# A change to a kernel

A Trainium2 kernel in raw Bass. Each change is traced through the code before it is run; then its result is given, and at the end why.

## The inputs

From the reference program:

~~~python
D_MODEL = 1024
BATCH = 1
SEQ = 1024
DEPTH = 1
DEC_BATCH = 1
DEC_SEQ = 256
PAST_LEN = 128
D_MIX = D_MODEL
HEAD_DIM = 64
D_ATTN = D_MIX // 2
N_HEADS = D_ATTN // HEAD_DIM
N_KV_HEADS = 2
Q_PER_KV = N_HEADS // N_KV_HEADS
D_KV = N_KV_HEADS * HEAD_DIM
D_CONV = D_MIX - D_ATTN
CONV_WIDTH = 31
CONV_PAD = CONV_WIDTH // 2
D_IN = D_ATTN + 2 * D_KV + 2 * D_CONV
N_EXPERTS = 16
CAPACITY_FACTOR = 2
D_EXPERT = D_MODEL
GRID_W = 64
ROPE_THETA = 10000.0
ROPE_AXIS_DIM = HEAD_DIM // 2
Q_BLOCK = 128
EPS = 1e-6
kernel_name = "hybrid_conformer_axialgqa_ec_moe_encoder"
_drawn_inputs = setup_inputs
def setup_inputs(seed: int = 0) -> dict:
    key = jax.random.key(seed)
    ks = jax.random.split(key, 24)
    f32 = jnp.float32
    nrm = lambda k, shape, sc: jax.random.normal(k, shape, f32) * sc
    D = D_MODEL
    return {
        "x_prompt": nrm(ks[0], (BATCH, SEQ, D), 1.0),
        "x_sample": nrm(ks[1], (DEC_BATCH, DEC_SEQ, D), 1.0),
        "c_prompt": nrm(ks[2], (BATCH, D), 1.0),
        "c_sample": nrm(ks[3], (DEC_BATCH, D), 1.0),
        "ada_w": nrm(ks[4], (DEPTH, D, 6 * D), 0.5 * D ** -0.5),
        "ada_b": nrm(ks[5], (DEPTH, 6 * D), 0.02),
        "norm_mix": 1.0 + nrm(ks[6], (DEPTH, D), 0.05),
        "w_in": nrm(ks[7], (DEPTH, D, D_IN), D ** -0.5),
        "q_norm": 1.0 + nrm(ks[8], (DEPTH, HEAD_DIM), 0.05),
        "k_norm": 1.0 + nrm(ks[9], (DEPTH, HEAD_DIM), 0.05),
        "conv_w": nrm(ks[10], (DEPTH, CONV_WIDTH, 1, D_CONV), CONV_WIDTH ** -0.5),
        "conv_b": nrm(ks[11], (DEPTH, D_CONV), 0.02),
        "conv_ln_g": 1.0 + nrm(ks[12], (DEPTH, D_CONV), 0.05),
        "conv_ln_b": nrm(ks[13], (DEPTH, D_CONV), 0.02),
        "w_out": nrm(ks[14], (DEPTH, D_MIX, D), D_MIX ** -0.5),
        "norm_ffn": 1.0 + nrm(ks[15], (DEPTH, D), 0.05),
        "w_router": nrm(ks[16], (DEPTH, D, N_EXPERTS), D ** -0.5),
        "w_gate": nrm(ks[17], (DEPTH, N_EXPERTS, D, D_EXPERT), D ** -0.5),
        "w_up": nrm(ks[18], (DEPTH, N_EXPERTS, D, D_EXPERT), D ** -0.5),
        "w_down": nrm(ks[19], (DEPTH, N_EXPERTS, D_EXPERT, D), D_EXPERT ** -0.5),
    }
def setup_inputs(seed=0):
    import zlib
    import numpy as np
    out = dict(_drawn_inputs(seed))
    spreads = {}
    factors = {'ada_b': 3.94,
     'norm_mix': 6.786,
     'q_norm': 8.0,
     'k_norm': 8.0,
     'conv_b': 8.0,
     'conv_ln_g': 7.046,
     'conv_ln_b': 8.0,
     'norm_ffn': 5.212}
    for name, (base, spread) in spreads.items():
        noise = np.random.default_rng([zlib.crc32(name.encode()), seed]).standard_normal(out[name].shape)
        drawn = base * np.exp(spread * noise) if base else spread * noise
        out[name] = __import__('jax').numpy.asarray(drawn.astype(out[name].dtype))
    for name, factor in factors.items():
        out[name] = (out[name] * factor).astype(out[name].dtype)
    return out
~~~

## The kernel

This version passes the check below. Parts that the changes do not touch are left out, as marked.

~~~python
from contextlib import ExitStack
import numpy as np
import concourse.bass as bass
from concourse import mybir
F32 = mybir.dt.float32
F32R = mybir.dt.float32r
U32 = mybir.dt.uint32
ACT = mybir.ActivationFunctionType
ALU = mybir.AluOpType
AX = mybir.AxisListType
P = 128
D = 1024
KC = D // P
SP_TOK, SS_TOK = 1024, 256
TOK = SP_TOK + SS_TOK
NT = TOK // P
NPAIR = NT // 2
HD = 64
NH = 8
NKV = 2
QPK = NH // NKV
DA = NH * HD
DKV = NKV * HD
DC = D - DA
CC = DC // P
TAPS = 31
# ... lines 27 to 35 left out
A_PROMPT = PAD
A_SAMPLE = PAD + SP_TOK + 2 * PAD
# ... lines 38 to 48 stand in the diff
ADA_SETS = ((SHIFT1, 4), (GATE1, 4), (SCALE2, 4))
ROW_C, ROW_NMIX, ROW_NFFN, ROW_CB, ROW_LG, ROW_LB, ROW_AB = 0, 16, 24, 32, 36, 40, 44
ROWS = ROW_AB + 48
def encoder_layer(nc, x_p, x_s, c_p, c_s, ada_w, ada_b, norm_mix, w_in, q_norm, k_norm, conv_w, conv_b,
# ... lines 53 to 58 left out
    Z1 = small + 16384
    Z2 = Z1 + 81920
    Z3 = Z2 + 93184
    at = {"small": small}
    def put(name, shape, dt, offset):
        return nc.alloc_sbuf_tensor_at(name, shape, dt, offset=offset)
# ... lines 65 to 71 left out
    ones = keep("ones", [P, P])
# ... lines 73 to 75 left out
    mod = keep("mod", [P, 6 * KC, 2])
    a1 = keep("a1", [P, KC, 2])
    a2 = keep("a2", [P, KC, 2])
    ss_x = keep("ss_x", [P, 2])
# ... lines 80 to 86 left out
    eps_col = keep("eps_col", [P, 1])
# ... lines 88 to 96 left out
    rope_c = put("rope_c", [P, 8, 2, HD], F32, at["small"])
    rope_s = put("rope_s", [P, 8, 2, HD], F32, at["small"] + 4096)
    gate1_row = put("gate1_row", [P, 2, D], F32, at["small"])
    assert at["small"] + 8192 <= Z1, at["small"] + 8192 - Z1
    x_in = put("x_in", [P, 2, D], F32, Z1)
    h_t = put("h_t", [P, 2, KC, 2 * P], F32, Z1 + 8192)
    w_in_sb = put("w_in_sb", [P, KC, D_IN], F32, Z1 + 24576)
    ada = [put(f"ada{k}", [P, 4 * ADA_BLOCK], F32, Z2 + 8192 * k if k < KC - 1 else Z1 + 8192) for k in range(KC)]
    rows = put("rows", [ROWS, P], F32, Z3)
    taps_row = put("taps_row", [TAPS, DC], F32, Z3 + 512)
    gains = put("gains", [P, 2, HD], F32, Z3 + 2560)
    ngains = put("ngains", [P, 2, HD], F32, Z3 + 3072)
    cos_sb = put("cos_sb", [P, 8, HD // 2], F32, Z1 + 16384)
    sin_sb = put("sin_sb", [P, 8, HD // 2], F32, Z1 + 17408)
    q_st = put("q_st", [P, NT, NH, P], F32R, Z2)
    k_hi = put("k_hi", [P, NKV, TOK], F32R, Z2 + 40960)
# ... lines 113 to 127 stand in the diff
    mix_t = put("mix_t", [P, CC, TOK], F32, Z1 + 57344)
# ... lines 129 to 137 stand in the diff
    h2_t = put("h2_t", [P, KC, 2 * P], F32, Z2 + 65536)
    w_hi = put("w_hi", [P, KC, D], F32R, Z2)
# ... lines 140 to 146 stand in the diff
    LOW2 = 32
    RANKED = LOW2 + NE
    aff_h = put("aff_h", [P, HT, 3, NE], F32, Z2 + 87040)
    aff_r = put("aff_r", [P, SS_TOK // P, NE], F32, Z2 + 87808)
    aff_p = put("aff_p", [RANKED, HALF], F32, Z1 + 77824)
# ... lines 152 to 187 left out
    with ExitStack() as ctx:
        two = [ctx.enter_context(nc.psum_tensor(f"banks{2 * i}", [P, 2, 512], F32)) for i in range(4)]
        def bank(k):
            return two[k // 2][:, k % 2, :]
# ... lines 192 to 200 left out
        x_loaded = sem("x_loaded")
# ... lines 202 to 214 left out
        tables_ready = sem("tables_ready")
        x_squared = sem("x_squared")
# ... lines 217 to 234 left out
        high_ready = sem("high_ready")
# ... lines 236 to 251 left out
        centred = sem("centred")
        squared = sem("squared")
        var_ready = sem("var_ready")
        root_ready = sem("root_ready")
        inv_ready = sem("inv_ready")
        scaled = sem("scaled")
        conv_out = sem("conv_out")
# ... lines 259 to 339 left out
                order(("x", p), 4)
        order(("q", NPAIR - 1, 0), 3)
# ... lines 342 to 347 stand in the diff
        def a_cols(p):
            return A_SAMPLE if group(p) else A_PROMPT + 2 * P * p
        def attention_phases():
            n = 0
            for t0, nt in ((0, SP_TOK // P), (SP_TOK // P, SS_TOK // P)):
# ... lines 353 to 364 left out
        def last_tile(i, l, first):
            j, t0, _, s0 = phases[i]
            if first:
# ... lines 368 to 378 stand in the diff
            for r, src, n in ((ROW_C, c_p[0], KC), (ROW_C + KC, c_s[0], KC), (ROW_NMIX, norm_mix[0], KC),
                              (ROW_NFFN, norm_ffn[0], KC), (ROW_CB, conv_b[0], CC), (ROW_LG, ln_g[0], CC),
                              (ROW_LB, ln_b[0], CC), (ROW_AB, ada_b[0], 6 * KC)):
                sp.dma_start(rows[r:r + n, :], src.rearrange("(k q) -> k q", q=P)).then_inc(rows_loaded, 16)
            sp.dma_start(taps_row[:, :], conv_w[0, :, 0, :]).then_inc(rows_loaded, 16)
            ada_view = ada_w[0].rearrange("(k q) n -> k q n", q=P)
            def ada_cols(s):
                c, n = ADA_SETS[s]
                return slice(P * c, P * c + ADA_BLOCK * n)
# ... lines 388 to 394 stand in the diff
                    sp.dma_start(sin_sb[:, :, :], rope_sin.rearrange("(t q) i -> q t i", q=P)).then_inc(gains_loaded, 16)
            w_view = w_in[0].rearrange("(k q) n -> q k n", q=P)
            sp.dma_start(w_in_sb[:, :, NQKV:], w_view[:, :, NQKV:]).then_inc(wu_loaded, 16)
            sp.dma_start(w_in_sb[:, :, 0:NQKV], w_view[:, :, 0:NQKV]).then_inc(wqkv_loaded, 16)
            for r, c in ((0, GATE1), (4, GATE2)):
                sp.dma_start(bias_rows[r:r + 4, :], ada_b[0, P * c:P * c + D].rearrange("(b n) -> b n", b=4)).then_inc(bias_rows_loaded, 16)
            sp.dma_start(router[:, :, :], w_router[0].rearrange("(k q) e -> q k e", q=P)).then_inc(router_loaded, 16)
# ... lines 402 to 408 stand in the diff
            for k in range(KC):
                if k == 2:
                    sp.wait_ge(qkv_ready, 2 * NT)
                sp.dma_start(ada2[k][:, :], ada_view[k, :, ada_cols(1)]).then_inc(ada_loaded[k // 2], 16)
            for k in range(KC):
                if k < KC - 1:
                    sp.wait_ge(ada_used, (KC - 1) + k + 1)
                else:
# ... lines 417 to 423 stand in the diff
            down_view = w_down[0].rearrange("e (k q) n -> e q k n", q=P)
            def load_gate_up(e, h, before=None):
                for i in range(KC // 2):
                    if before is not None:
                        sp.wait_ge(chunk_used, before + KC * h + 2 * i + 2)
                    pair = slice(2 * i, 2 * i + 2)
                    sp.dma_start(raw[h][:, pair, 0:D // 2], gate_view[e, h, :, pair, :]).then_inc(raw_loaded[2 * h + i // 2], 16)
                    sp.dma_start(raw[h][:, pair, D // 2:D], up_view[e, h, :, pair, :]).then_inc(raw_loaded[2 * h + i // 2], 16)
            def load_down(e, before=None):
                for i in range(KC // 2):
                    if before is not None:
                        sp.wait_ge(chunk_used, before + 2 * KC + 2 * i + 2)
                    pair = slice(2 * i, 2 * i + 2)
                    sp.dma_start(raw[2][:, pair, :], down_view[e, :, pair, :]).then_inc(raw_loaded[4 + i // 2], 16)
            for p in range(NPAIR):
                if p == 0:
                    sp.wait_ge(conv_out, 3 * CC)
                    sp.wait_ge(out_copied, STEPS + 1)
                else:
                    sp.wait_ge(x1_ready, 2 * p)
                sp.dma_start(x_again[:, :, :], x_rows(p)).then_inc(x_reloaded, 16)
                if p == NPAIR - 1:
                    sp.wait_ge(mix_ready, NT)
# ... lines 447 to 463 left out
        def _(pool):
            pool.memset(ident[:, :], 0.0).then_inc(ident_made, 1)
            pool.memset(ones[:, :], 1.0).then_inc(fills_made, 1)
            pool.memset(eps_col[:, :], EPS).then_inc(fills_made, 1)
# ... lines 468 to 471 left out
            pool.memset(a_t[:, :, 0:A_PROMPT], 0.0).then_inc(fills_made, 1)
            pool.memset(a_t[:, :, A_PROMPT + SP_TOK:A_SAMPLE], 0.0).then_inc(fills_made, 1)
            pool.memset(a_t[:, :, A_SAMPLE + SS_TOK:A_ROW], 0.0).then_inc(fills_made, 1)
# ... lines 475 to 484 left out
            pool.memset(v_one[:, :, :, HD:HD + 1], 1.0).then_inc(fills_made, 1)
            for q in range(NT):
# ... lines 487 to 489 left out
                    pool.wait_ge(rotated, q)
                pool.tensor_tensor(sq[:, :, :], qk[a][:, :, :], qk[a][:, :, :], ALU.mult).then_inc(sq_ready, 1)
# ... lines 492 to 498 stand in the diff
                        last = pool.tensor_tensor(out[:, h0:h0 + nh, :, b], even[:, h0:h0 + nh, :, 1 - b], t, ALU.mult)
                last.then_inc(rot2_ready, 1)
# ... lines 501 to 507 left out
            j0, t0, _, _ = phases[0]
# ... lines 509 to 522 left out
            for span in range(len(SPANS)):
                pool.wait_ge(conv_done[span], CC * TAPS)
# ... lines 525 to 545 left out
            def expert(e, more):
# ... lines 547 to 555 left out
                pool.indirect_dma_start(y_s_strips, bass.IndirectOffsetOnAxis(i_now[:, 3:4], axis=0), ye_s[:, :], None,
                                        compute_op=ALU.add).then_inc(scattered, 16)
                pool.wait_ge(y_p_ready, e + 2)
                pool.sem_inc(pool_steps, 1)
                pool.indirect_dma_start(y_p[0], bass.IndirectOffsetOnAxis(i_now[:, 2:3], axis=0), ye_p[:, :], None,
                                        compute_op=ALU.add).then_inc(scattered, 16)
# ... lines 562 to 567 left out
        def _(act):
# ... lines 569 to 581 left out
            def square_x(p):
                act.wait_ge(x_loaded, 16 * (p + 1))
# ... lines 584 to 592 stand in the diff
                n = turn_at["x", p] + i
                act.wait_ge(t_ready[n % 2], n // 2 + 1)
# ... lines 595 to 605 stand in the diff
                    src = bank(n % 2)[0:HD, :].rearrange("d (h q) -> d h q", h=4)
                    last = act.activation(q_st[0:HD, t, 4 * i:4 * i + 4, :], src, ACT.Copy)
                else:
                    src = bank(n % 2)[0:HD, 0:NKV * P].rearrange("d (j q) -> d j q", j=NKV)
                    act.activation(k_hi[0:HD, :, P * t:P * (t + 1)], src, ACT.Copy)
                    last = act.activation(k_hi[HD:P, :, P * t:P * (t + 1)], src, ACT.Copy)
                last.then_inc(high_ready, 1)
            def copies(p, a):
# ... lines 614 to 617 left out
                act.wait_ge(qkv_ready, 2 * q + 1)
# ... lines 619 to 625 stand in the diff
            def sigmoid(p, i):
# ... lines 627 to 630 left out
                act.activation(sig[:, n % 2, :], bank(2 + n % 2)[:, 256:512], ACT.Sigmoid).then_inc(sig_ready, 1)
# ... lines 632 to 661 left out
            def squares(s):
                for c in range(CC):
# ... lines 664 to 672 stand in the diff
                    act.activation(c_t[s][:, c, :], c_t[s][:, c, :], ACT.Silu, scale=cols[:, ROW_LG + c:ROW_LG + c + 1],
                                   bias=cols[:, ROW_LB + c:ROW_LB + c + 1]).then_inc(conv_out, 1)
# ... lines 675 to 686 stand in the diff
                act.activation(probs[:, h % 2, 0:P * nk], two[h % 2][:, :, :].rearrange("p b n -> p (b n)")[:, 0:P * nk], ACT.Exp,
                               bias=negmax[:, h:h + 1]).then_inc(probs_ready, 1)
# ... lines 689 to 700 left out
            def high_weights(k):
                act.wait_ge(w_out_loaded, 16)
                act.wait_ge(q_copied, SP_TOK // P * NKV * QPK)
                act.activation(w_hi[:, k, :], w_out_sb[:, k, :], ACT.Copy).then_inc(w_hi_ready, 1)
            def tile_high(q):
# ... lines 706 to 712 stand in the diff
            exponent(0, 0, phases[0][2])
            for i, (j, t0, nt, s0) in enumerate(phases):
                def soft(l, first, last):
                    n = (l + s0) * QPK
                    nxt_nk = nt if not last else phases[i + 1][2] if i + 1 < len(phases) else None
                    for h in range(QPK):
# ... lines 719 to 723 left out
                        if h == 2 and not (first and i == 0):
                            mix_out(*last_tile(i, l, first))
                if t0 == 0:
# ... lines 727 to 738 stand in the diff
                            high_weights(k)
                    if j == 1:
# ... lines 741 to 751 stand in the diff
                act.wait_ge(x1_ready, q + 1)
# ... lines 753 to 757 left out
                act.activation(xn2[:, a, :], x1[:, a, :], ACT.Square, accum_out=ss_x[:, 0:1]).then_inc(x1_squared, 1)
                act.wait_ge(x1_squared, q + 1)
                act.activation(rt_x[:, 0:1], ss_x[:, 0:1], ACT.Sqrt, scale=1.0 / D, bias=eps_col[:, :]).then_inc(x1_root, 1)
            def h2_out(p):
                if p:
                    act.wait_ge(logits_ready, p)
                for i in range(0, 4, 2):
                    n = 4 * p + i
                    act.wait_ge(t2_ready[n % 2], n // 2 + 1)
                    for c in range(2):
                        k = 2 * i + c
                        last = act.activation(h2_t[:, k, :], bank(4 + n % 2)[:, 256 * c:256 * (c + 1)], ACT.Identity,
                                              scale=a2[:, k, group(p):group(p) + 1],
                                              bias=mod[:, SHIFT2 + k, group(p):group(p) + 1])
# ... lines 772 to 796 left out
            def split_high(e, c):
                ph, k = c // KC, c % KC
                act.wait_ge(raw_loaded[c // 4], (32 if ph == 2 else 64) * (e + 1))
                act.wait_ge(chunk_used, STREAM * e + c + 1)
                act.activation(high[c % RING][:, :], raw[ph][:, k, :], ACT.Copy).then_inc(hi_ready, 1)
# ... lines 802 to 804 left out
            def silu_rows(e, h):
                act.wait_ge(chunk_used, RING + STREAM * e + KC * (h + 1))
                act.activation(hid[:, 512 * h:512 * h + 512], bank(2 * h), ACT.Silu).then_inc(sil_ready, 1)
# ... lines 808 to 813 left out
            def strips_x(e):
                act.wait_ge(xs_turned, e + 1)
                for k in range(KC):
                    last = act.activation(xs_t[:, k, :], bank(7)[:, CAP_S * k:CAP_S * (k + 1)], ACT.Identity,
                                          scale=a2[:, k, 1:2], bias=mod[:, SHIFT2 + k, 1:2])
# ... lines 819 to 822 left out
            act.wait_ge(mix_ready, NT)
# ... lines 824 to 835 left out
            def expert(e, more):
# ... lines 837 to 840 left out
                split_high(e, 15)
                silu_rows(e, 0)
                split_high(e, 16)
                split_high(e, 17)
# ... lines 845 to 855 stand in the diff
                if more:
# ... lines 857 to 867 left out
        def _(pe):
# ... lines 869 to 875 left out
            def mod_step(s, k, w, loaded):
                if s == 0 and k == 0:
                    pe.wait_ge(silu_ready, 1)
                if s and k == 0:
                    pe.wait_ge(rows_copied, s)
                pe.wait_ge(ada_loaded[k // 2], 32 * loaded)
                for j in range(ADA_SETS[s][1]):
                    last = pe.matmul(bank(2)[STRIP * j:STRIP * (j + 1), :], silu_pad[:, k, :], w[:, ADA_BLOCK * j:ADA_BLOCK * (j + 1)],
                                     start=(k == 0), stop=(k == KC - 1))
                last.then_inc(rows_ready if k == KC - 1 else ada_used, 1)
# ... lines 886 to 972 left out
            pe.wait_ge(qkv_copied, 2 * NT)
# ... lines 974 to 985 stand in the diff
                pe.matmul(out, ident[:, row:row + 1].to_broadcast([P, m]), mod_rows[:, c:c + n], start=True, stop=False)
                for i in range(n // 256):
                    last = pe.matmul(out[:, 256 * i:256 * (i + 1)], ident[0:8, bias_row + i:bias_row + i + 1].to_broadcast([8, m]),
                                     bias_rows[:, :], start=False, stop=(i == n // 256 - 1))
                return last
            def gate_row(n):
                g, half = n // 2, n % 2
                if n >= 2:
# ... lines 994 to 1000 stand in the diff
            for n in range(4):
                gate_row(n)
            for k in range(KC):
                mod_step(2, k, ada2[k], 3)
            pe.wait_ge(mod_ready, 2)
# ... lines 1006 to 1016 stand in the diff
                    pe.wait_ge(probs_ready, n - 1)
# ... lines 1018 to 1051 left out
            j0, t00, nt0, _ = phases[0]
            scores(0, 0, j0, t00, nt0, first=True)
            scores(1, 1, j0, t00, nt0, first=True)
            for i, (j, t0, nt, s0) in enumerate(phases):
# ... lines 1056 to 1072 left out
                if t0 == 0:
                    steps_of(pe, nt, attend)
# ... lines 1075 to 1090 stand in the diff
                    pe.wait_ge(mix_gated, q - 1)
                attn, conv = tile_parts(mix_lo, c_lo, q)
# ... lines 1093 to 1189 left out
            def gate_up(e, h, k):
                chunk(e, KC * h + k, x_hi[:, k, :], x_lo[:, k, :], 2 * h)
# ... lines 1192 to 1235 left out
            def expert(e, more):
# ... lines 1237 to 1246 left out
                gate_up(e, 1, 2)
                gate_up(e, 1, 3)
                turn_strips(e)
# ... lines 1250 to 1259 stand in the diff
                    pe.wait_ge(xs_scaled, e + 2)
                turn_hid(e, 1)
# ... lines 1262 to 1283 left out
        def _(dve):
# ... lines 1285 to 1292 left out
            for g in range(2):
# ... lines 1294 to 1299 left out
                for b in range(2):
                    dve.tensor_tensor(out_c[:, :, :, b], cos_sb[:, :, :], over_tiles(gain[:, :, b]), ALU.mult).then_inc(tables_ready, 1)
                dve.tensor_tensor(out_s[:, :, :, 0], sin_sb[:, :, :], over_tiles(ngain[:, :, 1]), ALU.mult).then_inc(tables_ready, 1)
                dve.tensor_tensor(out_s[:, :, :, 1], sin_sb[:, :, :], over_tiles(gain[:, :, 0]), ALU.mult).then_inc(tables_ready, 1)
            def norm_x(p):
                dve.wait_ge(x_root, p + 1)
                dve.reciprocal(rs_x[:, :], rt_x[:, :]).then_inc(x_recip, 1)
                dve.wait_ge(x_recip, p + 1)
                for a in range(2):
                    dve.tensor_scalar(x_in[:, a, :], x_in[:, a, :], rs_x[:, a:a + 1], None, ALU.mult).then_inc(x_normed, 1)
# ... lines 1310 to 1312 left out
            def mod_cols(s, turned=7):
                c0, nb = ADA_SETS[s]
                for j in range(nb):
                    c = c0 + 4 * j
                    bias = cols[:, ROW_AB + c:ROW_AB + c + 4].unsqueeze(2).to_broadcast([P, 4, 2])
# ... lines 1318 to 1322 left out
            def scale_of(out, norm_row, scale_col):
                gain = cols[:, norm_row:norm_row + KC].unsqueeze(2).to_broadcast([P, KC, 2])
                dve.scalar_tensor_tensor(out=out[:, :, :], in0=mod[:, scale_col:scale_col + KC, :], scalar=1.0, in1=gain,
                                         op0=ALU.add, op1=ALU.mult).then_inc(scale_ready, 1)
# ... lines 1327 to 1333 stand in the diff
                    k = 2 * i + c
                    last = dve.tensor_scalar(h_t[:, (p + 1) % 2, k, :], bank(n % 2)[:, 256 * c:256 * (c + 1)], a1[:, k, g:g + 1],
# ... lines 1336 to 1342 stand in the diff
                    src = bank(n % 2)[0:HD, :].rearrange("d (h q) -> d h q", h=4)
                    last = dve.tensor_tensor(q_st[HD:P, t, 4 * i:4 * i + 4, :], src,
                                             q_st[0:HD, t, 4 * i:4 * i + 4, :].bitcast(F32), ALU.subtract)
                else:
                    src = bank(n % 2)[0:HD, 0:NKV * P].rearrange("d (j q) -> d j q", j=NKV)
                    for lo in (0, HD):
# ... lines 1349 to 1351 left out
            def qk_norm(q):
                a = q % 2
                dve.wait_ge(sq_ready, q + 1)
                dve.tensor_reduce(ss_q[:, a, :], sq[:, :, :], AX.X, ALU.add).then_inc(sq_summed, 1)
                dve.wait_ge(q_root, q + 1)
                dve.reciprocal(rs_q[:, a, :], rt_q[:, a, :]).then_inc(q_recip, 1)
                dve.wait_ge(q_recip, q + 1)
                dve.tensor_tensor(qk[a][:, :, :], qk[a][:, :, :], rs_q[:, a, :].unsqueeze(2).to_broadcast([P, 10, HD]),
# ... lines 1360 to 1366 stand in the diff
                dve.tensor_tensor(qk[a][:, :, :], rot1[:, :, :], rot2[:, :, :], ALU.add).then_inc(rotated, 1)
# ... lines 1368 to 1374 stand in the diff
                if isinstance(k, int) and k == 0:
                    dve.tensor_scalar(c_t[s][:, c, :], a_t[:, c, o:o + n], taps[:, c, 0:1], cols[:, ROW_CB + c:ROW_CB + c + 1],
                                      ALU.mult, ALU.add).then_inc(conv_done[s], 1)
                else:
                    dve.wait_ge(conv_done[s], k * CC + (c + 1 - CC))
                    dve.scalar_tensor_tensor(out=c_t[s][:, c, :], in0=a_t[:, c, bass.ds(k + o, n)], scalar=taps[:, c, bass.ds(k, 1)],
                                             in1=c_t[s][:, c, :], op0=ALU.mult, op1=ALU.add).then_inc(conv_done[s], 1)
            def some_taps(s, first, last):
# ... lines 1383 to 1399 stand in the diff
                if p:
                    low_out(p - 1, 0, 0)
# ... lines 1402 to 1426 left out
                for i in range(3):
                    low_out(NPAIR - 1, a, i)
# ... lines 1429 to 1456 stand in the diff
            scale_of(a2, ROW_NFFN, SCALE2)
            def maximum(n, h, nk):
# ... lines 1459 to 1470 left out
            def divide(step):
                dve.wait_ge(weighed, step * QPK + 2 * QPK)
                o = bank(6)[:, 0:QPK * (HD + 1)].rearrange("q (h d) -> q h d", h=QPK)
                dve.reciprocal(rsum[:, :, :], o[:, :, HD:HD + 1]).then_inc(sums_inverted, 1)
                dve.wait_ge(sums_inverted, step + 1)
# ... lines 1476 to 1502 stand in the diff
                    step_taps(0)
                    maximum(n + 3, 3, nt)
# ... lines 1505 to 1511 left out
                    steps_of(dve, nt, between)
                elif j == 0:
# ... lines 1514 to 1524 stand in the diff
                    low_weights(7)
                    between(1, False, True)
# ... lines 1527 to 1529 left out
            def gate_mix(q):
# ... lines 1531 to 1536 left out
                dve.tensor_tensor(x1[:, a, :], two[a][:, :, :].rearrange("p b n -> p (b n)"), gate1_row[:, g, :], ALU.mult).then_inc(mix_gated, 1)
            def norm_x1(q):
                a = q % 2
                dve.wait_ge(x1_root, q + 1)
                dve.reciprocal(rs_x[:, 0:1], rt_x[:, 0:1]).then_inc(x1_recip, 1)
                dve.wait_ge(x1_recip, q + 1)
                dve.tensor_scalar(xn2[:, a, :], x1[:, a, :], rs_x[:, 0:1], None, ALU.mult).then_inc(xn2_ready, 1)
            def h2_out(p):
# ... lines 1545 to 1547 left out
                for i in range(1, 4, 2):
                    n = 4 * p + i
                    dve.wait_ge(t2_ready[n % 2], n // 2 + 1)
                    for c in range(2):
                        k = 2 * i + c
# ... lines 1553 to 1559 stand in the diff
            gate_mix(0)
# ... lines 1561 to 1574 left out
            def shift_logits(g, lg, v, m):
# ... lines 1576 to 1578 left out
                dve.tensor_tensor(v, lg, m.unsqueeze(len(m.shape)).to_broadcast(list(v.shape)), ALU.subtract).then_inc(router_shifted, 1)
            def affinities(g, v, m, inv):
                dve.wait_ge(router_exp, g + 1)
                dve.tensor_reduce(m, v, AX.X, ALU.add).then_inc(router_sum, 1)
                dve.wait_ge(router_sum, g + 1)
                dve.reciprocal(inv, m).then_inc(router_inv, 1)
# ... lines 1585 to 1758 left out
~~~

## The check

Each version is built for the chip and then run in the instruction-level simulator with its race detector on. The run must end, and the outputs must be finite and agree with the reference within bounds. A version can fail by a data race, a semaphore race, a deadlock, NaN or inf, wrong values, a read of memory that it has not written, or a refusal by the build. The simulator fills memory that was never written with NaN and refuses most reads of bytes that still belong to an earlier tile.

## Change 1, to the kernel above

~~~diff
--- before.py
+++ after.py
@@ -38,11 +38,9 @@
 A_LEN = A_SAMPLE + SS_TOK + PAD
 A_ROW = A_LEN + 4
 C_SAMPLE = SP_TOK + 2 * PAD
-SPANS = ((0, SP_TOK // 2), (SP_TOK // 2, SP_TOK // 2), (C_SAMPLE, SS_TOK))
-SPAN = SP_TOK // 2
+FIRST = 3 * P
+SPANS = ((C_SAMPLE, SS_TOK), (0, FIRST), (FIRST, SP_TOK - FIRST))
 PROMPT_TILES = SP_TOK // P
-STEP_TAPS = 2
-assert STEP_TAPS * 2 * PROMPT_TILES >= TAPS
 SHIFT1, SCALE1, GATE1, SHIFT2, SCALE2, GATE2 = (i * KC for i in range(6))
 ADA_BLOCK = 512
 STRIP = 32
@@ -113,15 +111,16 @@
     k_lo = put("k_lo", [P, NKV, TOK], F32R, Z2 + 51200)
     v_one = put("v_one", [P, NT, NKV, HD + 1], F32, Z2 + 61440)
     a_t = put("a_t", [P, CC, A_ROW], F32, Z2 + 71680)
-    junk = put("junk", [P, D], F32, Z3 + 4096)
-    qk = [put(f"qk{i}", [P, 10, HD], F32, Z3 + 8192 + 2560 * i) for i in range(2)]
-    sq = put("sq", [P, 10, HD], F32, Z3 + 13312)
+    junk = put("junk", [P, 2, 2, D], F32, Z1 + 8192)
+    qk = [put(f"qk{i}", [P, 10, HD], F32, Z3 + 10240 + 2560 * i) for i in range(2)]
+    sq = put("sq", [P, 10, HD], F32, Z3 + 15360)
     rot1 = sq
-    rot2 = put("rot2", [P, 10, HD], F32, Z3 + 15872)
-    sig = put("sig", [P, 2, 2 * P], F32, Z3 + 18432)
+    rot2 = put("rot2", [P, 10, HD], F32, Z3 + 17920)
+    sig = put("sig", [P, 2, 2 * P], F32, Z2 + 4096 * (SP_TOK // P - 2))
     ada2_at = [Z1, Z1 + 8192] + [Z1 + 32768 + 8192 * i for i in range(KC - 2)]
     ada2 = [put(f"ada2_{k}", [P, 4 * ADA_BLOCK], F32, ada2_at[k]) for k in range(KC)]
-    c_t = [put(f"c_t{i}", [P, CC, n], F32, Z3 + 8192 * i) for i, (_, n) in enumerate(SPANS)]
+    c_at = (Z3, Z3 + 4096, Z3 + 10240)
+    c_t = [put(f"c_t{i}", [P, CC, n], F32, c_at[i]) for i, (_, n) in enumerate(SPANS)]
     w_out_sb = put("w_out_sb", [P, KC, D], F32, Z1)
     probs = put("probs", [P, 2, SP_TOK], F32, Z1 + 32768)
     probs_t = put("probs_t", [P, KC, QPK, P], F32, Z1 + 40960)
@@ -129,9 +128,9 @@
     q_now = put("q_now", [P, 2, P], F32R, Z1 + 77824)
     out_rows = put("out_rows", [P, QPK, HD], F32, Z1 + 78848)
     rsum = put("rsum", [P, QPK, 1], F32, Z1 + 79872)
-    sq_c = [put(f"sq_c{i}", [P, CC, SPANS[i][1]], F32, o) for i, o in enumerate((Z1 + 16384, Z1 + 45056, Z2 + 88064))]
-    rt_c = [put(f"rt_c{i}", [P, SPANS[i][1]], F32, o) for i, o in enumerate((Z1 + 24576, Z1 + 53248, Z2 + 92160))]
-    rs_c = [put(f"rs_c{i}", [P, SPAN], F32, o) for i, o in enumerate((Z1 + 26624, Z1 + 55296))]
+    sq_c = [put(f"sq_c{i}", [P, CC, SPANS[i][1]], F32, o) for i, o in enumerate((Z1 + 16384, Z1 + 20480, Z1 + 40960))]
+    rt_c = [put(f"rt_c{i}", [P, SPANS[i][1]], F32, o) for i, o in enumerate((Z1 + 26624, Z1 + 27648, Z1 + 51200))]
+    rs_c = [put(f"rs_c{i}", [P, SPANS[i][1]], F32, o) for i, o in enumerate((Z1 + 29184, Z1 + 30208, Z1 + 53760))]
     x_again = put("x_again", [P, 2, D], F32, Z1 + 32768)
     x1 = put("x1", [P, 2, D], F32, Z1 + 40960)
     xn2 = put("xn2", [P, 2, D], F32, Z1 + 49152)
@@ -140,7 +139,7 @@
     w_lo = put("w_lo", [P, KC, D], F32R, Z1)
     s_hi = put("s_hi", [P, 2, KC, P], F32R, Z2 + 73728)
     mix_lo = put("mix_lo", [P, CC, TOK], F32R, Z1 + 57344)
-    c_lo = [put(f"c_lo{i}", [P, CC, n], F32R, Z3 + 8192 * i) for i, (_, n) in enumerate(SPANS)]
+    c_lo = [put(f"c_lo{i}", [P, CC, n], F32R, c_at[i]) for i, (_, n) in enumerate(SPANS)]
     logits_t = put("logits_t", [NE, TOK], F32, Z2 + 81920)
     HALF = SP_TOK // 2
     HT = HALF // P
@@ -342,6 +341,10 @@
         order(("q", NPAIR - 1, 1), 3)
         def group(p):
             return 1 if p == NPAIR - 1 else 0
+        def pair(p):
+            return (p + NPAIR - 1) % NPAIR
+        def tile(q):
+            return 2 * pair(q // 2) + q % 2
         def x_rows(p):
             src = x_s[0] if group(p) else x_p[0, 2 * P * p:2 * P * (p + 1), :]
             return src.rearrange("(a q) d -> q a d", q=P)
@@ -368,11 +371,11 @@
                 pj, pt0, pnt, _ = phases[i - 1]
                 return s0 - 1, pt0 + pnt - 1, pj
             return l + (s0 - 1), l + (t0 - 1), j
-        MEAN_BANK = (0, 1, 3)
-        VAR_BANK = (1, 1, 3)
+        STAT_BANK = (((3, 0, SS_TOK),), ((6, 0, FIRST),), ((1, 0, 512), (3, 512, SP_TOK - FIRST)))
         def tile_parts(t_mix, t_c, q):
-            o = P * (q % (SPAN // P))
-            return t_mix[:, :, P * q:P * (q + 1)], t_c[q // (SPAN // P)][:, :, o:o + P]
+            s = 0 if q >= PROMPT_TILES else 1 if q < FIRST // P else 2
+            o = P * (q - (PROMPT_TILES, 0, FIRST // P)[s])
+            return t_mix[:, :, P * q:P * (q + 1)], t_c[s][:, :, o:o + P]
         block = ctx.enter_context(nc.Block())
         @block.sync
         def _(sp):
@@ -388,7 +391,7 @@
             for k in range(KC):
                 sp.dma_start(ada[k][:, :], ada_view[k, :, ada_cols(0)]).then_inc(ada_loaded[k // 2], 16)
                 if k == 3:
-                    sp.dma_start(x_in[:, :, :], x_rows(0)).then_inc(x_loaded, 16)
+                    sp.dma_start(x_in[:, :, :], x_rows(pair(0))).then_inc(x_loaded, 16)
                     sp.dma_start(gains[:, 0, :], q_norm[0].partition_broadcast(P)).then_inc(gains_loaded, 16)
                     sp.dma_start(gains[:, 1, :], k_norm[0].partition_broadcast(P)).then_inc(gains_loaded, 16)
                     sp.dma_start(cos_sb[:, :, :], rope_cos.rearrange("(t q) i -> q t i", q=P)).then_inc(gains_loaded, 16)
@@ -402,7 +405,7 @@
             for p in range(1, NPAIR):
                 n = turn_at["x", p - 1] + 3
                 sp.wait_ge(t_ready[n % 2], n // 2 + 1)
-                sp.dma_start(x_in[:, :, :], x_rows(p)).then_inc(x_loaded, 16)
+                sp.dma_start(x_in[:, :, :], x_rows(pair(p))).then_inc(x_loaded, 16)
             n = turn_at["x", NPAIR - 1] + 3
             sp.wait_ge(t_ready[n % 2], n // 2 + 1)
             sp.wait_ge(qkv_ready, 2 * NT - 4)
@@ -417,7 +420,7 @@
                     sp.wait_ge(rows_ready, 2)
                 sp.dma_start(ada2[k][:, :], ada_view[k, :, ada_cols(2)]).then_inc(ada_loaded[k // 2], 16)
             sp.wait_ge(rows_ready, 3)
-            sp.wait_ge(scaled, CC)
+            sp.wait_ge(scaled, 2 * CC)
             sp.dma_start(w_out_sb[:, :, :], w_out[0].rearrange("(k q) n -> q k n", q=P)).then_inc(w_out_loaded, 16)
             gate_view = w_gate[0].rearrange("e (k q) (h n) -> e h q k n", q=P, h=2)
             up_view = w_up[0].rearrange("e (k q) (h n) -> e h q k n", q=P, h=2)
@@ -492,7 +495,7 @@
                 pool.wait_ge(q_normed, q + 1)
                 even = qk[a][:, :, :].rearrange("p h (i b) -> p h i b", b=2)
                 out = rot2[:, :, :].rearrange("p h (i b) -> p h i b", b=2)
-                tab = rope_s[:, q % 8, :, :].rearrange("p g (i b) -> p g i b", b=2)
+                tab = rope_s[:, tile(q) % 8, :, :].rearrange("p g (i b) -> p g i b", b=2)
                 for b in range(2):
                     for g, h0, nh in ((0, 0, NH), (1, NH, NKV)):
                         t = tab[:, g:g + 1, :, b].to_broadcast([P, nh, HD // 2])
@@ -584,9 +587,7 @@
                 if p:
                     act.wait_ge(x_recip, p)
                 for a in range(2):
-                    if p or a:
-                        act.wait_ge(x_squared, 2 * p + a)
-                    act.activation(junk[:, :], x_in[:, a, :], ACT.Square, accum_out=ss_x[:, a:a + 1]).then_inc(x_squared, 1)
+                    act.activation(junk[:, (p + 1) % 2, a, :], x_in[:, a, :], ACT.Square, accum_out=ss_x[:, a:a + 1]).then_inc(x_squared, 1)
                 act.wait_ge(x_squared, 2 * p + 2)
                 act.activation(rt_x[:, :], ss_x[:, :], ACT.Sqrt, scale=1.0 / D, bias=eps_col[:, :]).then_inc(x_root, 1)
             def x_out(p, i):
@@ -595,11 +596,11 @@
                 for c in range(2):
                     k = 2 * i + c
                     last = act.activation(h_t[:, (p + 1) % 2, k, :], bank(n % 2)[:, 256 * c:256 * (c + 1)], ACT.Identity,
-                                          scale=a1[:, k, group(p):group(p) + 1],
-                                          bias=mod[:, SHIFT1 + k, group(p):group(p) + 1])
+                                          scale=a1[:, k, group(pair(p)):group(pair(p)) + 1],
+                                          bias=mod[:, SHIFT1 + k, group(pair(p)):group(pair(p)) + 1])
                 last.then_inc(t_free[n % 2], 1)
             def high_out(p, a, i):
-                t = 2 * p + a
+                t = tile(2 * p + a)
                 n = turn_at["q", p, a] + i
                 act.wait_ge(t_ready[n % 2], n // 2 + 1)
                 if i < 2:
@@ -619,7 +620,7 @@
                 act.activation(qk[a][:, 0:NH, :], bank(4 + a).rearrange("p (h d) -> p h d", h=NH), ACT.Copy).then_inc(qkv_copied, 1)
                 act.wait_ge(qkv_ready, 2 * q + 2)
                 act.activation(qk[a][:, NH:NH + NKV, :], bank(6 + a)[:, 0:DKV].rearrange("p (h d) -> p h d", h=NKV), ACT.Copy)
-                act.activation(v_one[:, q, :, 0:HD], bank(6 + a)[:, DKV:2 * DKV].rearrange("p (h d) -> p h d", h=NKV),
+                act.activation(v_one[:, tile(q), :, 0:HD], bank(6 + a)[:, DKV:2 * DKV].rearrange("p (h d) -> p h d", h=NKV),
                                ACT.Copy).then_inc(qkv_copied, 1)
                 act.wait_ge(sq_summed, q + 1)
                 act.activation(rt_q[:, a, :], ss_q[:, a, :], ACT.Sqrt, scale=1.0 / HD, bias=eps_col[:, :]).then_inc(q_root, 1)
@@ -664,9 +665,10 @@
                     act.wait_ge(centred, CC * s + c + 1)
                     act.activation(sq_c[s][:, c, :], c_t[s][:, c, :], ACT.Square).then_inc(squared, 1)
             def root(s):
-                n = SPANS[s][1]
                 act.wait_ge(var_ready, s + 1)
-                act.activation(rt_c[s][:, :], bank(VAR_BANK[s])[:, 0:n], ACT.Sqrt, scale=1.0 / DC, bias=eps_col[:, :]).then_inc(root_ready, 1)
+                for b, c0, c1 in STAT_BANK[s]:
+                    last = act.activation(rt_c[s][:, c0:c1], bank(b)[:, 0:c1 - c0], ACT.Sqrt, scale=1.0 / DC, bias=eps_col[:, :])
+                last.then_inc(root_ready, 1)
             def silu_span(s):
                 for c in range(CC):
                     act.wait_ge(scaled, CC * s + c + 1)
@@ -675,12 +677,14 @@
             def gate_row_out(n):
                 act.wait_ge(gate_rows_ready, n + 1)
                 act.activation(gate1_row[:, n // 2, 512 * (n % 2):512 * (n % 2) + 512], bank(4 + n % 2), ACT.Copy).then_inc(gate_rows_copied, 1)
+            squares(0)
+            squares(1)
+            root(0)
+            root(1)
             copy_rows(1)
             for n in range(4):
                 gate_row_out(n)
             copy_rows(2)
-            squares(0)
-            root(0)
             act.sem_inc(turn_bank_free, 2)
             def exponent(n, h, nk):
                 act.wait_ge(max_ready, n + 1)
@@ -706,7 +710,7 @@
                 if q >= 2:
                     act.wait_ge(mix_ready, q - 1)
                 act.wait_ge(out_copied, (phases[1][3] + q if q < PROMPT_TILES else phases[3][3] + q - PROMPT_TILES) + 2)
-                act.wait_ge(conv_out, CC * (q // (SPAN // P) + 1))
+                act.wait_ge(conv_out, CC * (1 if q >= PROMPT_TILES else 2 if q < FIRST // P else 3))
                 attn, conv = tile_parts(mix_t, c_t, q)
                 act.activation(s_hi[:, q % 2, 0:CC, :], attn, ACT.Copy)
                 act.activation(s_hi[:, q % 2, CC:KC, :], conv, ACT.Copy).then_inc(s_hi_ready, 1)
@@ -727,12 +731,11 @@
                     steps_of(act, nt, soft)
                     if j == 0:
                         silu_span(0)
+                        silu_span(1)
                 else:
                     soft(0, True, False)
                     for k in range(3 if j == 0 else 2):
                         high_weights(6 * j + k)
-                    if j == 1:
-                        squares(2)
                     soft(1, False, True)
                     if j == 0:
                         for k in range(3, 6):
@@ -741,11 +744,9 @@
                         tile_high(0)
                         tile_high(1)
                     if j == 0:
-                        squares(1)
+                        squares(2)
             mix_out(*last_tile(len(phases) - 1, phases[-1][2], False))
-            root(1)
             root(2)
-            silu_span(1)
             silu_span(2)
             def norm2(q):
                 a = q % 2
@@ -845,11 +846,12 @@
                 hid_high(e, 0)
                 split_high(e, 18)
                 strips_hid(e)
-                for c in range(19, 22):
-                    split_high(e, c)
-                silu_rows(e, 1)
+                split_high(e, 19)
+                split_high(e, 20)
                 if more:
                     strips_x(e + 1)
+                split_high(e, 21)
+                silu_rows(e, 1)
                 split_high(e, 22)
                 hid_high(e, 1)
                 split_high(e, 23)
@@ -974,12 +976,14 @@
             def mean(s):
                 for c in range(CC):
                     pe.wait_ge(conv_done[s], CC * (TAPS - 1) + c + 1)
-                    last = pe.matmul(bank(MEAN_BANK[s])[:, 0:SPANS[s][1]], ones[:, :], c_t[s][:, c, :], start=(c == 0), stop=(c == CC - 1))
+                    for b, c0, c1 in STAT_BANK[s]:
+                        last = pe.matmul(bank(b)[:, 0:c1 - c0], ones[:, :], c_t[s][:, c, c0:c1], start=(c == 0), stop=(c == CC - 1))
                 last.then_inc(mean_ready, 1)
             def variance(s):
                 pe.wait_ge(squared, CC * (s + 1))
                 for c in range(CC):
-                    last = pe.matmul(bank(VAR_BANK[s])[:, 0:SPANS[s][1]], ones[:, :], sq_c[s][:, c, :], start=(c == 0), stop=(c == CC - 1))
+                    for b, c0, c1 in STAT_BANK[s]:
+                        last = pe.matmul(bank(b)[:, 0:c1 - c0], ones[:, :], sq_c[s][:, c, c0:c1], start=(c == 0), stop=(c == CC - 1))
                 last.then_inc(var_ready, 1)
             def mod_row(out, row, bias_row, c, n):
                 m = out.shape[0]
@@ -994,7 +998,17 @@
                     pe.wait_ge(gate_rows_copied, n - 1)
                 mod_row(bank(4 + n % 2), STRIP * half + g, 2 * half, 0, 512).then_inc(gate_rows_ready, 1)
             last_turn = n_turns[0] - 1
-            for k in range(KC):
+            mean(0)
+            mod_step(1, 0, ada2[0], 2)
+            mod_step(1, 1, ada2[1], 2)
+            mean(1)
+            for k in range(2, 4):
+                mod_step(1, k, ada2[k], 2)
+            variance(0)
+            for k in range(4, 6):
+                mod_step(1, k, ada2[k], 2)
+            variance(1)
+            for k in range(6, KC):
                 mod_step(1, k, ada2[k], 2)
             mod_turn(1, 7)
             pe.wait_ge(bias_rows_loaded, 32)
@@ -1006,11 +1020,8 @@
             mod_turn(2, 7)
             for n in (last_turn - 1, last_turn):
                 pe.wait_ge(t_free[n % 2], n // 2 + 1)
-            mean(0)
-            variance(0)
             pe.wait_ge(gate_rows_copied, 4)
-            pe.wait_ge(centred, CC)
-            pe.wait_ge(root_ready, 1)
+            pe.wait_ge(root_ready, 2)
             def scores(n, h, j, t0, nk, first=False):
                 pe.wait_ge(q_copied, n + 1)
                 if not first:
@@ -1075,16 +1086,14 @@
                 elif j == 0:
                     attend(0, True, False)
                     pe.wait_ge(probs_ready, s0 * QPK)
-                    mean(1)
+                    mean(2)
                     attend(1, False, True)
-                    mean(2)
                 else:
                     attend(0, True, False)
-                    variance(1)
+                    variance(2)
                     attend(1, False, True)
             weigh(HEADS_ALL - 1, STEPS - 1, QPK - 1, *phases[-1][0:3])
             turn_out(STEPS - 1)
-            variance(2)
             pe.wait_ge(probs_ready, HEADS_ALL)
             def project_out(q, half):
                 if q >= 2:
@@ -1250,10 +1259,11 @@
                 gate_up(e, 1, 4)
                 pe.wait_ge(hs_copied, e + 1)
                 strips(e, 2)
-                for k in range(5, KC):
-                    gate_up(e, 1, k)
+                gate_up(e, 1, 5)
                 if more:
                     turn_xs(e + 1)
+                gate_up(e, 1, 6)
+                gate_up(e, 1, 7)
                 pe.wait_ge(y_p_ready, e + 1)
                 down(e, 0)
                 if more:
@@ -1327,7 +1337,7 @@
             scale_of(a1, ROW_NMIX, SCALE1)
             dve.wait_ge(scale_ready, 1)
             def x_out(p, i):
-                g = group(p)
+                g = group(pair(p))
                 n = turn_at["x", p] + i
                 dve.wait_ge(t_ready[n % 2], n // 2 + 1)
                 for c in range(2):
@@ -1336,7 +1346,7 @@
                                              mod[:, SHIFT1 + k, g:g + 1], ALU.mult, ALU.add)
                 last.then_inc(t_free[n % 2], 1)
             def low_out(p, a, i):
-                t = 2 * p + a
+                t = tile(2 * p + a)
                 n = turn_at["q", p, a] + i
                 dve.wait_ge(high_ready, 3 * t + i + 1)
                 if i < 2:
@@ -1360,7 +1370,7 @@
                                   ALU.mult).then_inc(q_normed, 1)
                 dve.wait_ge(q_normed, q + 1)
                 for g, h0, nh in ((0, 0, NH), (1, NH, NKV)):
-                    tab = rope_c[:, q % 8, g:g + 1, :].to_broadcast([P, nh, HD])
+                    tab = rope_c[:, tile(q) % 8, g:g + 1, :].to_broadcast([P, nh, HD])
                     dve.tensor_tensor(rot1[:, h0:h0 + nh, :], qk[a][:, h0:h0 + nh, :], tab, ALU.mult).then_inc(rot1_ready, 1)
                 dve.wait_ge(rot1_ready, 2 * q + 2)
                 dve.wait_ge(rot2_ready, q + 1)
@@ -1368,7 +1378,7 @@
             def gate_u(p, i):
                 n = CC * p + i
                 dve.wait_ge(sig_ready, n + 1)
-                dve.tensor_tensor(a_t[:, i, a_cols(p):a_cols(p) + 2 * P], bank(2 + n % 2)[:, 0:256], sig[:, n % 2, :],
+                dve.tensor_tensor(a_t[:, i, a_cols(pair(p)):a_cols(pair(p)) + 2 * P], bank(2 + n % 2)[:, 0:256], sig[:, n % 2, :],
                                   ALU.mult).then_inc(u_gated, 1)
             def tap(s, c, k):
                 o, n = SPANS[s]
@@ -1383,17 +1393,19 @@
                 for i in range(first, last):
                     tap(s, i % CC, i // CC)
             BESIDE = 40
+            S_TAPS, A_TAPS = ((0, 0), (0, 70), (70, 124), (124, 124), (124, 124)), ((0, 0), (0, 0), (0, 12), (12, 68), (68, 124))
             def beside(p, first, last):
-                if p >= NPAIR - 2:
-                    o = BESIDE * (p - NPAIR + 2)
-                    some_taps(0, o + first, o + last)
+                if p:
+                    todo = [(0, i) for i in range(*S_TAPS[p])] + [(1, i) for i in range(*A_TAPS[p])]
+                    n = len(todo)
+                    for s, i in todo[n * first // BESIDE:n * last // BESIDE]:
+                        tap(s, i % CC, i // CC)
             x_out(0, 1)
             x_out(0, 3)
             for p in range(NPAIR):
                 if p + 1 < NPAIR:
                     norm_x(p + 1)
-                if p == NPAIR - 2:
-                    dve.wait_ge(x_squared, NT)
+                if p == 1:
                     dve.wait_ge(fills_made, 6)
                 gate_u(p, 0)
                 beside(p, 0, 4)
@@ -1429,28 +1441,31 @@
             def centre(s):
                 dve.wait_ge(mean_ready, s + 1)
                 for c in range(CC):
-                    dve.scalar_tensor_tensor(out=c_t[s][:, c, :], in0=bank(MEAN_BANK[s])[:, 0:SPANS[s][1]], scalar=-1.0 / DC,
-                                             in1=c_t[s][:, c, :], op0=ALU.mult, op1=ALU.add).then_inc(centred, 1)
+                    for b, c0, c1 in STAT_BANK[s]:
+                        last = dve.scalar_tensor_tensor(out=c_t[s][:, c, c0:c1], in0=bank(b)[:, 0:c1 - c0], scalar=-1.0 / DC,
+                                                        in1=c_t[s][:, c, c0:c1], op0=ALU.mult, op1=ALU.add)
+                    last.then_inc(centred, 1)
             def scale_span(s):
-                n = SPANS[s][1]
                 dve.wait_ge(root_ready, s + 1)
-                if s == 2:
-                    dve.wait_ge(scaled, CC * s)
-                rs = rs_c[min(s, 1)]
-                dve.reciprocal(rs[:, 0:n], rt_c[s][:, :]).then_inc(inv_ready, 1)
+                dve.reciprocal(rs_c[s][:, :], rt_c[s][:, :]).then_inc(inv_ready, 1)
                 dve.wait_ge(inv_ready, s + 1)
                 dve.wait_ge(squared, CC * (s + 1))
                 for c in range(CC):
-                    dve.tensor_tensor(c_t[s][:, c, :], c_t[s][:, c, :], rs[:, 0:n], ALU.mult).then_inc(scaled, 1)
+                    dve.tensor_tensor(c_t[s][:, c, :], c_t[s][:, c, :], rs_c[s][:, :], ALU.mult).then_inc(scaled, 1)
             dve.wait_ge(u_gated, CC * NPAIR)
             dve.wait_ge(rotated, NT)
             n = n_turns[0] - 1
             dve.wait_ge(t_ready[n % 2], n // 2 + 1)
-            some_taps(0, 2 * BESIDE, 100)
+            AHEAD = 7
+            centre(0)
+            some_taps(2, 0, 2 * CC)
+            centre(1)
+            scale_span(0)
+            some_taps(2, 2 * CC, 5 * CC)
             dve.wait_ge(rows_turned, 2)
             mod_cols(1)
-            some_taps(0, 100, CC * TAPS)
-            centre(0)
+            scale_span(1)
+            some_taps(2, 5 * CC, AHEAD * CC)
             dve.wait_ge(rows_turned, 3)
             mod_cols(2)
             dve.wait_ge(mod_ready, 3)
@@ -1476,27 +1491,33 @@
                 dve.tensor_tensor(out_rows[:, :, :], o[:, :, 0:HD], rsum[:, :, :].to_broadcast([P, QPK, HD]), ALU.mult).then_inc(out_divided, 1)
             maximum(0, 0, phases[0][2])
             maximum(1, 1, phases[0][2])
-            scale_span(0)
             for i, (j, t0, nt, s0) in enumerate(phases):
                 def between(l, first, last):
                     n = (l + s0) * QPK
                     nxt_nk = nt if not last else phases[i + 1][2] if i + 1 < len(phases) else None
-                    def chunks(s, k):
-                        for c in range(CC):
-                            tap(s, c, k)
+                    def chunks(k, c0, c1):
+                        for c in range(c0, c1):
+                            tap(2, c, k)
                     def step_taps(m):
                         if t0:
                             return
-                        k = STEP_TAPS * l + STEP_TAPS * PROMPT_TILES * j
-                        full = not (last and j == NKV - 1)
-                        if m == 0:
-                            chunks(1, k)
-                        elif m == 1:
-                            chunks(2, k)
-                            if full:
-                                chunks(2, k + 1)
-                        elif full:
-                            chunks(1, k + 1)
+                        if j == 0:
+                            k = 2 * l + AHEAD
+                            if m == 0:
+                                chunks(k, 0, 3)
+                            elif m == 1:
+                                chunks(k, 3, 4)
+                                chunks(k + 1, 0, 2)
+                            else:
+                                chunks(k + 1, 2, 4)
+                        else:
+                            k = l + (AHEAD + 2 * PROMPT_TILES)
+                            if m == 0:
+                                chunks(k, 0, 2)
+                            elif m == 1:
+                                chunks(k, 2, 3)
+                            else:
+                                chunks(k, 3, 4)
                     maximum(n + 2, 2, nt)
                     if not (first and i == 0):
                         divide(l + (s0 - 1))
@@ -1514,11 +1535,10 @@
                     between(0, True, False)
                     for k in range(3):
                         low_weights(k)
-                    centre(1)
+                    centre(2)
                     between(1, False, True)
                     for k in range(3, 6):
                         low_weights(k)
-                    centre(2)
                 else:
                     between(0, True, False)
                     low_weights(6)
@@ -1553,7 +1573,6 @@
                         last = dve.tensor_scalar(h2_t[:, k, :], bank(4 + n % 2)[:, 256 * c:256 * (c + 1)], a2[:, k, g:g + 1],
                                                  mod[:, SHIFT2 + k, g:g + 1], ALU.mult, ALU.add)
                     last.then_inc(t2_free[n % 2], 1)
-            scale_span(1)
             scale_span(2)
             dve.wait_ge(gate_rows_copied, 4)
             dve.wait_ge(scale_ready, 2)
~~~

### Trace

1. Hunks, in order.
 - Constants: `SPANS` becomes sample 256, prompt 384, prompt 640. `STEP_TAPS` goes.
 - Buffers: `junk` to Z1+8192 as `[P,2,2,D]`. `qk`, `sq`, `rot2` move up. `sig` goes into `q_st`'s range. `c_t`, `sq_c`, `rt_c`, `rs_c`, `c_lo` are resized and moved.
 - New `pair`, `tile` and `STAT_BANK` (banks 3, 6, 1+3). `tile_parts` is remapped.
 - SP: `x_rows(pair(p))`, and `scaled` waits for 8.
 - Pool: rope table index by `tile(q)`.
 - ACT: `square_x` into `junk` halves, `x_out`, `high_out`, `v_one` by `tile`, `root` by parts, order of `squares`/`root`/`silu_span`, `conv_out` thresholds, expert order.
 - PE: `mean`/`variance` by parts, interleaved with `mod_step`; `root_ready` 2; expert order.
 - DVE: `x_out`, `low_out`, rope table, `gate_u`, `beside`, `centre`, `scale_span`, tap schedule.

2. Spans and tap counts. `tap` is called CC*TAPS = 124 times per span.
 - `S_TAPS` gives 70 + 54 = 124 at p = 1, 2. `A_TAPS` gives 12 + 56 + 56 = 124 at p = 2, 3, 4.
 - Span 2 takes k = 0..6 ahead (28 taps). In phase j = 0, k = 7+2l and 8+2l for l = 0..7 give 7..22. In phase j = 1, k = 23+l gives 23..30. All 31 are covered.
 - Span 1 needs prompt tokens up to 383+15 = 398. At p = 2 the tap starts after or beside `gate_u` of `pair(2)` = 1, tokens 256..511. Within p = 2 the list holds 54 sample taps and then 12 prompt taps, of 66. Entry 54 falls at `first` = 33 of 40, and the hidden calls of `gate_u(2, ...)` are interleaved, so its exact place is not printed. The first tap of `c` = 0 needs only `gate_u(2,0)`, which precedes `beside(p, 0, 4)`. Left open, minor.

3. Statistics banks. Span 2 is 640 wide: bank 1 takes columns 0..511 (2048 bytes) and bank 3 takes 512..639. No matmul exceeds 512 columns, as the PSUM page of the Trainium skill requires. Bank 6 for span 1 was last used by tile projections; PE waits `qkv_copied` 20 first. The two parts of span 2, whose groups are open together, each have their own bank and their own start at c = 0, so neither group clears the other. Closed.

4. Is the new `junk` free when `square_x(0)` writes it? `junk[:, 1, 0, :]` begins at Z1+8192+8192 = Z1+16384 and is 4096 bytes. `cos_sb` stands at Z1+16384 (1024 bytes) and `sin_sb` at Z1+17408. `square_x(0)` waits only `x_loaded` 16. The cosine DMA is issued after `x_in`'s and signals `gains_loaded`, and the DVE tables read it. The caller of `square_x(0)` lies in lines left out; a wait on `tables_ready` there would close this. Not decided by the printed lines, but a real candidate for a race.

5. The permutation. NPAIR = 5, and `pair(p)` = (p+4)%5 gives 4, 0, 1, 2, 3. `tile(q)` for q = 0..9 gives 8, 9, 0, 1, 2, 3, 4, 5, 6, 7. Loads, `group`, `a_cols`, `v_one` and the rope index all use it. For q = 0, `tile(0) % 8` = 0, the sample's own first positions. Data indices agree.

6. Are there counters that were computed from the data index? In `low_out`:
 `t = tile(2 * p + a)`
 `dve.wait_ge(high_ready, 3 * t + i + 1)`
 `high_ready` is raised once per `high_out`, i = 0, 1, 2, hence three per (p, a), in processing order. Before the change t = 2p+a equalled the processing index. Now:
 - (p, a) = (0,0): t = 8, so i = 0 waits for 25. Processing order gives 1.
 - (0,1): t = 9 waits for 28..30, against 4..6.
 - (1,0): t = 0 waits for 1..3, against 7..9, so it is too weak.
 - (4,1): t = 7 waits for 22..24, against 28..30.

7. Can `high_ready` reach 25 while DVE stands in the first `low_out`? DVE calls `low_out(p - 1, 0, 0)` in its loop under `if p:`, first at p = 1.
 - For 25, ACT must run `high_out` for eight whole tiles and one more, that is processing tiles 0..8.
 - Each waits `t_ready` of its turn, a PE transpose of the final `qk[a]`. That value is written by `dve.tensor_tensor(qk[a]..., rot1, rot2, ALU.add).then_inc(rotated, 1)` in DVE's own `qk_norm`.
 - The DVE queue is strict FIFO by the Trainium skill's tensor engine page, so the `qk_norm` of later pairs stands behind the blocked wait. With p = 1, at most tiles 0 and 1 can have been normalised, so `high_ready` is at most 6.
 - `t_free` for the turn's bank is a second brake. The scratch `qk` has two buffers only, so ACT cannot run more than two tiles ahead of DVE.

8. Could a hidden increment of `high_ready` fill the gap? The only visible producer is `last.then_inc(high_ready, 1)` in `high_out`. The old wait `3 * t + i + 1` in processing order fits exactly three per tile, and an extra 19 or more would have made it void. No changed line adds one. The wait of 25 is never met.

9. Remaining places.
 - `sig` at Z2+24576 takes 2048 bytes in `q_st` tile 6, which is processed only at p = 4, a late write.
 - `sq_c[2]` at Z1+40960, 10240 bytes, lies on `probs_t`, whose chunks are 2048 bytes each. The sample phases use it, by lines left out. That would come after the stop of step 7.
 - `w_out_sb` over `rs_c[1]` waits `scaled` 8, which covers spans 0 and 1.
 - The expert reorder moves `strips_x` and `turn_xs` together on ACT and PE. Both come too late to matter.

10. Weighing. The wait in `low_out` is certain on every schedule: DVE needs 25 from a counter whose producers need DVE to go on. The overlap of `junk` with `cos_sb` could be met earlier, but it rests on unseen lines. The one of `sq_c[2]` with `probs_t` is later. The forecast is that DVE stops at its first `low_out`, ACT and PE stop behind it, and the run ends in deadlock.

Verdict before the run: it deadlocks (chance of passing: 3 in 100).

### Result

The version failed with a data race.

~~~text
RaceCondition: Single-core race (core 0)
WRITE(junk_100) without proper synchronization with prior op READ(cos_sb_93) which is DVE instruction #10, but this WRITE is only synchronized with DVE instructions through #1.
Prior Instruction I-5589 : DVE TensorTensor out=[dt.float32@rope_c_75_set+65:[[1024, 128], [128, 8], [2, 32]]] in=[dt.float32@cos_sb_93_set:[[256, 128], [1, 256]], dt.float32@gains_91_set+65:[[128, 128], [0, 8], [2, 32]]] op=AluOpType.mult  update:S[tables_ready]++1
Current Instruction I-851 : ACT Activation wait:S[x_loaded]>=16 out=[dt.float32@junk_100_set+2048:[[4096, 128], [1, 1024]], dt.float32@ss_x_57_set:[[2, 128], [1, 1]]] in=[dt.float32@x_in_78_set:[[2048, 128], [1, 1024]], 0, 1, 0] func=ActivationFunctionType.Square  update:S[x_squared]++1
~~~

## Trying a fix

Step 4 found it: `junk_100` at element 2048 is Z1+16384, still read as `cos_sb_93`. Both tables can move to Z3+4096, which old `junk` vacated. Also mended: step 6's `high_ready` count and step 9's likely `probs_t` overlap; a wait for `root_ready` 3 is added before projection reuses banks 1 and 3.

~~~diff
--- before.py
+++ after.py
@@ -105,6 +105,6 @@
     gains = put("gains", [P, 2, HD], F32, Z3 + 2560)
     ngains = put("ngains", [P, 2, HD], F32, Z3 + 3072)
-    cos_sb = put("cos_sb", [P, 8, HD // 2], F32, Z1 + 16384)
-    sin_sb = put("sin_sb", [P, 8, HD // 2], F32, Z1 + 17408)
+    cos_sb = put("cos_sb", [P, 8, HD // 2], F32, Z3 + 4096)
+    sin_sb = put("sin_sb", [P, 8, HD // 2], F32, Z3 + 5120)
     q_st = put("q_st", [P, NT, NH, P], F32R, Z2)
     k_hi = put("k_hi", [P, NKV, TOK], F32R, Z2 + 40960)
@@ -129,5 +129,5 @@
     out_rows = put("out_rows", [P, QPK, HD], F32, Z1 + 78848)
     rsum = put("rsum", [P, QPK, 1], F32, Z1 + 79872)
-    sq_c = [put(f"sq_c{i}", [P, CC, SPANS[i][1]], F32, o) for i, o in enumerate((Z1 + 16384, Z1 + 20480, Z1 + 40960))]
+    sq_c = [put(f"sq_c{i}", [P, CC, SPANS[i][1]], F32, o) for i, o in enumerate((Z1 + 16384, Z1 + 20480, Z2 + 81920))]
     rt_c = [put(f"rt_c{i}", [P, SPANS[i][1]], F32, o) for i, o in enumerate((Z1 + 26624, Z1 + 27648, Z1 + 51200))]
     rs_c = [put(f"rs_c{i}", [P, SPANS[i][1]], F32, o) for i, o in enumerate((Z1 + 29184, Z1 + 30208, Z1 + 53760))]
@@ -1096,4 +1096,5 @@
             turn_out(STEPS - 1)
             pe.wait_ge(probs_ready, HEADS_ALL)
+            pe.wait_ge(root_ready, 3)
             def project_out(q, half):
                 if q >= 2:
@@ -1349,5 +1350,5 @@
                 t = tile(2 * p + a)
                 n = turn_at["q", p, a] + i
-                dve.wait_ge(high_ready, 3 * t + i + 1)
+                dve.wait_ge(high_ready, 3 * (2 * p + a) + i + 1)
                 if i < 2:
                     src = bank(n % 2)[0:HD, :].rearrange("d (h q) -> d h q", h=4)
~~~

The tables at Z3+4096 to Z3+6144 meet only `c_t[1]`, which DVE first writes at p = 2, after its own table reads. `high_ready` again counts in processing order. `sq_c[2]` ends at Z2+92160, inside the `a_t` range whose taps are over. `root(2)` needs no projection, so the new wait closes no cycle. The risk lies in left-out lines: `sig` inside `q_st`, `junk` over `h_t`, and the tap order at p = 1 and 2. Chance of passing: 60 in 100.

The patched version failed with a data race.

~~~text
RaceCondition: Single-core race (core 0)
WRITE(aff_h_145) without proper synchronization with prior op READ(sq_c2_126) which is PE instruction #2204, but this WRITE is only synchronized with PE instructions through #2197.
Prior Instruction I-4042 :  PE Matmult out=[dt.float32@banks0_set+512:[[1024, 128], [1, 512]]] in=[dt.float32@sq_c2_126_set+1280:[[2560, 128], [1, 512]], dt.float32@ones_50_set:[[128, 128], [1, 128]]] start_tensor_calc=False stop_tensor_calc=False tile_size=(128, 128) tile_position=(0, 0) 
Current Instruction I-717 :  PL Memset wait:S[conv_done2]>=124 out=[dt.float32@aff_h_145_set+16:[[192, 128], [48, 4], [1, 16]]] mode=Const constant=0  update:S[padding_made]++1
~~~

### A second try, on top of the first

The first race no longer shows and DVE passed `low_out`, but the patch brought a fault of its own: `sq_c2_126` at Z2+81920 reaches Z2+92160 over `aff_h_145` at Z2+87040. The matmul reads element 1280, channel 2, hence from Z2+87040. Pool's memset at element 16 waits only for `conv_done2` 124, so it is not ordered after PE #2204. Both affinity tiles must stay clear. The sample uses two key tiles, likely `probs_t` chunks 0 and 1; from Z1+45056 there are 12288 bytes before `mix_t`, room for the 10240 of squares. The roots and reciprocals need 2560 each; Z2+88064 to Z2+93184, where the old version kept span 2's squares and roots, holds both exactly.

~~~diff
--- before.py
+++ after.py
@@ -129,7 +129,7 @@
     out_rows = put("out_rows", [P, QPK, HD], F32, Z1 + 78848)
     rsum = put("rsum", [P, QPK, 1], F32, Z1 + 79872)
-    sq_c = [put(f"sq_c{i}", [P, CC, SPANS[i][1]], F32, o) for i, o in enumerate((Z1 + 16384, Z1 + 20480, Z2 + 81920))]
-    rt_c = [put(f"rt_c{i}", [P, SPANS[i][1]], F32, o) for i, o in enumerate((Z1 + 26624, Z1 + 27648, Z1 + 51200))]
-    rs_c = [put(f"rs_c{i}", [P, SPANS[i][1]], F32, o) for i, o in enumerate((Z1 + 29184, Z1 + 30208, Z1 + 53760))]
+    sq_c = [put(f"sq_c{i}", [P, CC, SPANS[i][1]], F32, o) for i, o in enumerate((Z1 + 16384, Z1 + 20480, Z1 + 45056))]
+    rt_c = [put(f"rt_c{i}", [P, SPANS[i][1]], F32, o) for i, o in enumerate((Z1 + 26624, Z1 + 27648, Z2 + 88064))]
+    rs_c = [put(f"rs_c{i}", [P, SPANS[i][1]], F32, o) for i, o in enumerate((Z1 + 29184, Z1 + 30208, Z2 + 90624))]
     x_again = put("x_again", [P, 2, D], F32, Z1 + 32768)
     x1 = put("x1", [P, 2, D], F32, Z1 + 40960)
~~~

The squares occupy Z1+45056 to Z1+55296, where the old version kept `sq_c[1]` and `rt_c[1]` at the same stage, before `x1` and `xn2` need those bytes. Roots and reciprocals fill Z2+88064 to Z2+93184, clear of both affinity tiles, and end at Z3. No wait changes, so no deadlock is added. The remaining risk is the projection and expert stages, whose left-out lines may hold another overlap or count. Chance of passing: 77 in 100.

The patched version passed the check.

The run confirms both moves; the patched version was not run on a chip. It cures both races and keeps the change. Not proven alone: the `high_ready` count, and the `root_ready` 3 wait and `probs_t` move, guesses at left-out lines; that wait may over-order, holding projection behind `root(2)`. "meet only `c_t[1]`" is false: `c_lo[1]` shares `c_at`. That `aff_r` too must stay clear is not shown: the message names only `aff_h`.

## Why change 1 failed

The rule is from the messages: a write needs a synchronisation chain from each earlier reader of its bytes on another engine. Before the change `junk` at Z3+4096 lay apart from the tables; after it, the first square writes over `cos_sb` with a wait on `x_loaded` alone, which orders it after no table read.

A chip could be harmed too (not run): the architecture page of the Trainium skill calls unsynchronised access to one memory by parallel engines a real hazard.

The trace in hindsight. Step 4 computed the right overlap but left it "Not decided by the printed lines". The printed code spoke against a hidden `tables_ready` wait: the old `junk` lay apart from the tables, so `square_x` did not need one for them, and the diff adds none.

Step 10 ranked the `low_out` wait first as certain, and its forecast of a deadlock is not what the run reported: the race sits at the first square, before any `low_out`. Steps 6 to 8 hold as arithmetic and name a separate fault, likely a deadlock, which no run showed; the patched version waits for `3 * (2 * p + a) + i + 1`.

Step 9's overlap of `sq_c[2]` with `probs_t` was not shown by a run either. A sample phase likely uses two chunks, Z1+40960 to Z1+45056; in the patched version `sq_c[2]` starts behind them.

To carry over. When a scratch buffer is moved or enlarged, intersect its bytes, slice by slice, with every buffer alive during its use, and require that each earlier read is ordered before the write, for instance by a direct wait or a chain of waits. A wait the old placement never needed should not be presumed.
